# A change to a kernel

A Trainium2 kernel in Tile. Each change is traced through the code before it is run; then its result is given, and at the end why.

## The inputs

From the reference program:

~~~python
D_MODEL = 1024
BATCH = 1
SEQ = 128
DEPTH = 2
DEC_BATCH = 1
DEC_SEQ = 512
PAST_LEN = 128
GRID_W = 64
N_EVEN = (DEPTH + 1) // 2
N_ODD = DEPTH // 2
N_MOD = 9
D_FF = 2816
EPS = 1e-6
CONV_CH = D_MODEL // 2
CONV_W = 31
HG_HEADS = 4
HG_KDIM = 128
HG_VDIM = 128
HG_WIDTH = HG_HEADS * HG_KDIM
HG_CHUNK = 64
EVEN_IN = 2 * CONV_CH + 5 * HG_WIDTH
EVEN_MIX = CONV_CH + HG_HEADS * HG_VDIM
N_HEADS = 16
N_KV_HEADS = 4
HEAD_DIM = 64
GROUP = N_HEADS // N_KV_HEADS
WINDOW = 128
BLOCK = 128
ODD_IN = (N_HEADS + 2 * N_KV_HEADS) * HEAD_DIM
ROPE_AX = HEAD_DIM // 2
ROPE_BASE = 10000.0
kernel_name = 'hybrid_diffusion_conv_hgrn2_swa_step'
F32 = jnp.float32
_drawn_inputs = setup_inputs
def setup_inputs(seed: int = 0) -> dict:
    key = jax.random.key(seed)
    ks = jax.random.split(key, 26)
    nrm = lambda k, shape, s: jax.random.normal(k, shape, F32) * s
    return {
        'x_prompt': nrm(ks[0], (BATCH, SEQ, D_MODEL), 1.0),
        'x_sample': nrm(ks[1], (DEC_BATCH, DEC_SEQ, D_MODEL), 1.0),
        'c': nrm(ks[2], (DEC_BATCH, D_MODEL), 1.0),
        'state_hgrn': nrm(ks[3], (DEC_BATCH, N_EVEN, 2, HG_HEADS, HG_KDIM, HG_VDIM), 0.5),
        'cache_k': nrm(ks[4], (DEC_BATCH, N_ODD, PAST_LEN, N_KV_HEADS, HEAD_DIM), 1.0),
        'cache_v': nrm(ks[5], (DEC_BATCH, N_ODD, PAST_LEN, N_KV_HEADS, HEAD_DIM), 1.0),
        'c_ctx': nrm(ks[6], (D_MODEL,), 1.0),
        'w_mod': nrm(ks[7], (DEPTH, D_MODEL, N_MOD * D_MODEL), 0.5 * D_MODEL ** -0.5),
        'b_mod': nrm(ks[8], (DEPTH, N_MOD * D_MODEL), 0.02),
        'norm_g': 1.0 + nrm(ks[9], (DEPTH, 3, D_MODEL), 0.05),
        'ffn_w_in': nrm(ks[10], (DEPTH, 2, D_MODEL, 2 * D_FF), D_MODEL ** -0.5),
        'ffn_w_out': nrm(ks[11], (DEPTH, 2, D_FF, D_MODEL), D_FF ** -0.5),
        'ev_w_in': nrm(ks[12], (N_EVEN, D_MODEL, EVEN_IN), D_MODEL ** -0.5),
        'ev_w_out': nrm(ks[13], (N_EVEN, EVEN_MIX, D_MODEL), EVEN_MIX ** -0.5),
        'conv_w': nrm(ks[14], (N_EVEN, CONV_W, CONV_CH), CONV_W ** -0.5),
        'conv_b': nrm(ks[15], (N_EVEN, CONV_CH), 0.02),
        'conv_ln_g': 1.0 + nrm(ks[16], (N_EVEN, CONV_CH), 0.05),
        'conv_ln_b': nrm(ks[17], (N_EVEN, CONV_CH), 0.02),
        'hg_lb_raw': nrm(ks[18], (2, DEPTH + 1, HG_WIDTH), 0.5),
        'hg_norm_g': 1.0 + nrm(ks[19], (N_EVEN, HG_VDIM), 0.05),
        'od_w_in': nrm(ks[20], (N_ODD, D_MODEL, ODD_IN), D_MODEL ** -0.5),
        'od_w_out': nrm(ks[21], (N_ODD, N_HEADS * HEAD_DIM, D_MODEL), (N_HEADS * HEAD_DIM) ** -0.5),
        'q_norm_g': 1.0 + nrm(ks[22], (N_ODD, HEAD_DIM), 0.05),
        'k_norm_g': 1.0 + nrm(ks[23], (N_ODD, HEAD_DIM), 0.05),
        'sinks': nrm(ks[24], (N_ODD, N_HEADS), 0.5),
    }
def setup_inputs(seed=0):
    import zlib
    import numpy as np
    out = dict(_drawn_inputs(seed))
    spreads = {}
    factors = {'state_hgrn': 8.0,
     'cache_k': 4.079,
     'cache_v': 3.157,
     'conv_b': 8.0,
     'conv_ln_g': 6.819,
     'conv_ln_b': 8.0,
     'hg_norm_g': 7.774,
     'q_norm_g': 8.0,
     'sinks': 64.0}
    for name, (base, spread) in spreads.items():
        noise = np.random.default_rng([zlib.crc32(name.encode()), seed]).standard_normal(out[name].shape)
        drawn = base * np.exp(spread * noise) if base else spread * noise
        out[name] = __import__('jax').numpy.asarray(drawn.astype(out[name].dtype))
    for name, factor in factors.items():
        out[name] = (out[name] * factor).astype(out[name].dtype)
    return out
~~~

## The kernel

This version passes the check below. Parts that the changes do not touch are left out, as marked.

~~~python
import collections
from contextlib import ExitStack
import concourse.bass as bass
import concourse.tile as tile
from concourse import mybir
from concourse._compat import with_exitstack
F32 = mybir.dt.float32
F32R = mybir.dt.float32r
I32 = mybir.dt.int32
U8 = mybir.dt.uint8
AF = mybir.ActivationFunctionType
ALU = mybir.AluOpType
AX = mybir.AxisListType
P = 128
D = 1024
KD = D // P
TP, TS = 128, 512
T = TP + TS
CH = 384
CHUNKS = ((CH, T - CH), (0, CH))
DFF = 2816
HALVES = ((320, 320), (0, 320))
HW = 320
PARTS = ((0, 6), (6, 6), (12, 6), (18, 4))
HEADS = 4
LEVELS = 7
NB = T // P
CONV_W = 31
N_PAIRS, N_SLOTS, N_WIDE = 16, 18, 6
WIDE, WIDE_ROOM = T + 45, 704
AHEAD = 400
FIRST = 100000
PE_TICKS = 0.32
TAILS = {6: (3, 2), 4: (4, 3), 2: (7, 6)}
PLAIN, EARLY, FIRST_TWO = 2, 2, 2
IN_SHARE = 0.4
POST_AHEAD = 200
KEPT = 10
APART = {6: 2, 4: 3, 2: 4}
SKIP = 2
ODD_START = (1, 1, 0, 0)
LAG, GROUPS = 1, (1, 2, 1)
STEP, NORM_STEP = 2800, 3500
SPLIT_AHEAD = 100
EPS = 1e-6
EVEN_ORDER = "b0 a0 a1 q0 s0 c1 g0 q1 d0 s1 c2 g1 c3 n0 q2 d1 s2 v1 g2 q3 d2 s3 g3 x0 e0 m06 d3 m68".split()
NEG = -1.0e30
R_COND, R_BMOD, R_NG, R_CB, R_CG, R_CLB, R_LB, R_HG, R_QK, R_CW = 0, 16, 160, 208, 212, 216, 220, 244, 245, 247
N_ROWS = 371
def segments(c0, n):
    out = []
    if c0 < TP:
        out.append((c0, min(TP, c0 + n) - c0, 0))
    s = max(c0, TP)
    if c0 + n > s:
        out.append((s, c0 + n - s, 1))
    return out
def cut(n):
    return CHUNKS if n % 3 == 1 else HALVES
def blocks(c0, w):
    return [min(t, c0 + w - P) for t in range(c0, c0 + w, P)]
def run(steps):
    for _ in steps:
        pass
class Trunk:
    def __init__(self, ctx, tc, i, o):
        self.tc, self.nc, self.i, self.o = tc, tc.nc, i, o
        pool = lambda name, bufs: ctx.enter_context(tc.tile_pool(name=name, bufs=bufs))
# ... lines 69 to 73 left out
        self.stp.tile([P, 48], F32, name="pad", bufs=1)
# ... lines 75 to 77 left out
        self.held = {}
        self.tmp = pool("tmp", 3)
        self.small = pool("small", 2)
        self.psum = ctx.enter_context(tc.tile_pool(name="psum", bufs=1, space=bass.MemoryType.PSUM))
        self.fillers, self.points = [], []
        self.upcoming, self.ready, self.mod_acc = [], {}, {}
        self.scans, self.norm = [], []
        self.hhi, self.hlo = [None] * KD, [None] * KD
        self.full, self.B, self.operand = {}, {}, []
        self.banks(6, 0, 1)
    def pair(self, name, dtype=F32):
        assert name not in self.held, name
        j = self.free_pairs.pop(0)
        self.held[name] = ("pair", j)
        return self.slots.tile([P, 2, T], dtype, tag=f"pair{j}", name=name)
    def two(self, name, dtype):
        if self.free_pairs:
            t = self.pair(name, dtype)
            return t[:, 0], t[:, 1]
        self.held[name] = ("two", None)
        return self.slot(f"{name}hi", dtype), self.slot(f"{name}lo", dtype)
    def slot(self, name, dtype=F32, n=T):
        assert name not in self.held, name
        if n > T:
            j = next(j for j in self.free_slots if j < N_WIDE)
            self.free_slots.remove(j)
            self.held[name] = ("slot", j)
            return self.slots.tile([P, WIDE_ROOM], dtype, tag=f"slot{j}", name=name)[:, :n]
        never = float("inf")
        halves = [x for x in self.halves if x[2] == dtype]
        age = {"half": self.freed["half", halves[0][0], halves[0][1]] if halves else never,
               "slot": self.freed["slot", self.free_slots[0]] if self.free_slots else never,
               "pair": self.freed["pair", self.free_pairs[0]] if self.free_pairs else never}
        order = ("slot", "half", "pair")
        if self.spread_out:
            order = sorted(order, key=age.get) if dtype == F32 else ("slot", "half", "pair")
            if dtype == F32 and len(self.free_slots) <= KEPT:
                order = sorted(("half", "pair"), key=age.get) + ["slot"]
        kind = next(k for k in order if age[k] < never)
        if kind == "slot":
            j = next((j for j in self.free_slots if j >= N_WIDE and not self.spread_out), self.free_slots[0])
            self.free_slots.remove(j)
            self.held[name] = ("slot", j)
            return self.slots.tile([P, WIDE_ROOM if j < N_WIDE else T], dtype, tag=f"slot{j}", name=name)[:, :n]
        if kind == "half":
            half = halves[0]
            self.halves.remove(half)
        else:
            j = self.free_pairs.pop(0)
            t = self.slots.tile([P, 2, T], dtype, tag=f"pair{j}", name=name)
            half = (j, 0, dtype, t)
            self.halves.append((j, 1, dtype, t))
            self.freed["half", j, 1] = self.freed["pair", j]
        self.held[name] = ("half", half)
        return half[3][:, half[1], :n]
    def free(self, *names):
        for name in names:
            kind, j = self.held.pop(name)
            if kind == "two":
                self.free(f"{name}hi", f"{name}lo")
                continue
            if kind == "all":
                self.free(*j)
                continue
            self.clock += 1
            if kind == "half":
                self.halves.append(j)
                self.freed["half", j[0], j[1]] = self.clock
                kind, j = "pair", j[0]
                both = [x for x in self.halves if x[0] == j]
                if len(both) < 2:
                    continue
                self.halves = [x for x in self.halves if x[0] != j]
            self.freed[kind, j] = self.clock
            (self.free_slots if kind == "slot" else self.free_pairs).append(j)
    def banks(self, n_mm, n_acc=0, n_mod=0):
        n_aux = 8 - n_mm - n_acc - n_mod
        self.bank, b = {}, 0
        for kind, n in (("mod", n_mod), ("mm", n_mm), ("acc", n_acc), ("aux", n_aux)):
            self.bank[kind] = list(range(b, b + n))
            b += n
    def ps(self, kind, name):
        ring = self.bank[kind]
        ring.append(ring.pop(0))
        return self.psum.tile([P, 512], F32, tag=f"bank{ring[-1]}", name=name)
    def mm(self, name):
        return self.ps("mm", name)
    def aux(self, name):
        return self.ps("aux", name)
    def fill(self, n=1):
        for _ in range(n):
            if self.fillers:
                self.fillers.pop(0)()
    def plan(self, n, shares):
        total, at, done = sum(shares), 0.0, 0
        self.points = []
        for share in shares:
            at += share
            upto = min(n, int(n * at / total + 0.999))
            self.points.append(upto - done)
            done = upto
    def point(self):
        if self.points:
            self.fill(self.points.pop(0))
    def constants(self):
        nc, c, i = self.nc, self.const, self.i
        self.ident = c.tile([P, P], F32, name="ident")
        nc.sync.dma_start(out=self.ident, in_=i["ident"])
        self.one = c.tile([P, 1], F32, name="one")
        nc.gpsimd.memset(self.one, 1.0)
        self.zero = c.tile([P, 1], F32, name="zero")
        nc.gpsimd.memset(self.zero, 0.0)
        self.eps = c.tile([P, 1], F32, name="eps")
        nc.gpsimd.memset(self.eps, EPS)
        self.eps5 = c.tile([P, 1], F32, name="eps5")
        nc.gpsimd.memset(self.eps5, 1e-5)
        self.ones_d = c.tile([P, 1], F32, name="ones_d")
        nc.gpsimd.memset(self.ones_d, 1.0 / D)
        self.ones_v = c.tile([P, 1], F32, name="ones_v")
        nc.gpsimd.memset(self.ones_v, 1.0 / P)
        self.ones_c = c.tile([P, P], F32, name="ones_c")
        nc.gpsimd.memset(self.ones_c, 1.0 / 512)
        self.bones = c.tile([P, 2], F32, name="bones")
# ... lines 201 to 203 left out
        self.vecs = c.tile([P, 3 * P], F32, name="vecs")
        self.cond = c.tile([P, KD, 2], F32, name="cond")
        self.pick = c.tile([P, 33], F32, name="pick")
        self.modv = [c.tile([P, 9, KD, 2], F32, name=f"modv{l}") for l in range(2)]
        self.modA = c.tile([P, 6, KD, 2], F32, name="modA")
        self.modG = c.tile([P, 6, KD, 2], F32, name="modG")
    def vec_block(self, b):
        nc = self.nc
        n = min(P, N_ROWS - b * P)
        vr = self.slot(f"vr{b}", n=P)
        nc.sync.dma_start(out=vr[0:n, :], in_=self.i["vecs"][b * P:b * P + n, :])
        ps = self.aux(f"vps{b}")
        nc.tensor.transpose(ps[:, 0:n], vr[0:n, :], self.ident[0:n, 0:n])
        nc.scalar.copy(out=self.vecs[:, b * P:b * P + n], in_=ps[:, 0:n])
        self.free(f"vr{b}")
    def load_x(self):
        nc, i = self.nc, self.i
        self.xt = self.xp.tile([P, KD, T], F32, name="x")
# ... lines 222 to 232 left out
    def transpose_x(self, rows):
        nc = self.nc
        sums = self.small.tile([P, 16], F32, tag="rs", name="xsum", bufs=4)
        for b in range(NB):
            for h in range(2):
                sq = self.tmp.tile([P, 512], F32, tag="tmp", name="xsq")
                nc.scalar.activation(out=sq, in_=rows[b][h], func=AF.Square,
                                     accum_out=sums[:, h * NB + b:h * NB + b + 1])
                ps = self.mm(f"xps{b}_{h}")
                for j in range(4):
                    nc.tensor.transpose(ps[:, j * P:(j + 1) * P], rows[b][h][:, j * P:(j + 1) * P], self.ident)
                nc.vector.tensor_copy(self.xt[:, h * 4:h * 4 + 4, b * P:(b + 1) * P],
                                      ps.rearrange("p (j t) -> p j t", t=P))
                self.free(f"xr{b}_{h}")
        r = self.small.tile([P, 16], F32, tag="rs", name="r_x", bufs=4)
        r = r[:, 0:NB]
        nc.vector.tensor_tensor(out=r, in0=sums[:, 0:NB], in1=sums[:, NB:2 * NB], op=ALU.add)
        nc.scalar.activation(out=r, in_=r, func=AF.Sqrt, scale=1.0 / D, bias=self.eps)
        nc.vector.reciprocal(out=r, in_=r)
        pb = []
        for c, (c0, w) in enumerate(HALVES):
            pb.append(self.ps("acc", f"nb0_{c}"))
            for b in range(NB):
                t0, t1 = max(b * P, c0), min(b * P + P, c0 + w)
                if t0 < t1:
                    self.spread(r[:, b:b + 1], pb[c][:, t0 - c0:t1 - c0], t0 - b * P)
        return pb
    def conditions(self):
        nc = self.nc
        self.cond32 = self.slot("cond32", n=KD * 32).rearrange("p (k c) -> p k c", c=32)
        nc.gpsimd.memset(self.cond32, 0.0)
        nc.gpsimd.memset(self.pick, 0.0)
        nc.gpsimd.memset(self.pick[:, 1:2], 1.0)
        for c in range(2):
            for out in (self.cond32, self.cond):
                nc.scalar.activation(out=out[:, :, c], in_=self.vecs[:, R_COND + c * KD:R_COND + (c + 1) * KD],
                                     func=AF.Silu)
    def mod_piece(self, l, slot, q):
        nc = self.nc
        ps = self.aux(f"mps{l}_{slot}_{q}")
        for kh in range(2):
            raw = self.load_w(self.i["w_mod"][l, kh * 512:(kh + 1) * 512, slot * D + q * 256:slot * D + (q + 1) * 256],
                              f"wm{l}_{slot}_{q}_{kh}")
            for j in range(4):
                nc.tensor.matmul(ps[32 * j:32 * j + 32, 0:256], lhsT=self.cond32[:, kh * 4 + j, :], rhs=raw[:, j, :],
                                 start=(kh == 0), stop=(kh == 1), tile_position=(0, 32 * j), skip_group_check=True)
        sb = self.tmp.tile([P, 512], F32, tag="tmp", name=f"msb{l}_{slot}_{q}")[:, 0:256]
        nc.scalar.copy(out=sb, in_=ps[:, 0:256])
        for t in range(2):
            nc.tensor.transpose(ps[:, 256 + t * P:256 + (t + 1) * P], sb[:, t * P:(t + 1) * P], self.ident)
        ks = slice(2 * q, 2 * q + 2)
        nc.vector.tensor_reduce(out=self.modv[l][:, slot, ks, :],
                                in_=ps[:, 256:512].rearrange("p (t j c) -> p t c j", j=4, c=32)[:, :, 0:2, :],
                                axis=AX.X, op=ALU.add)
        self.mod_use(l, slot, ks)
    def mod_step(self, l, slot, k):
        nc = self.nc
        if k == 0:
            self.mod_acc[l, slot] = [[self.slot(f"ma{slot}_{c}_{j}", n=512) for j in range(2)] for c in range(2)]
        w = self.load_w(self.i["w_mod"][l, k * P:(k + 1) * P, slot * D:(slot + 1) * D], f"wm{l}_{slot}_{k}")
        for c in range(2):
            for j in range(2):
                acc, part = self.mod_acc[l, slot][c][j], w[:, 0, j * 512:(j + 1) * 512]
                col = self.cond[:, k, c:c + 1]
                if k == 0:
                    nc.vector.tensor_scalar(out=acc, in0=part, scalar1=col, scalar2=None, op0=ALU.mult)
                else:
                    nc.vector.scalar_tensor_tensor(out=acc, in0=part, scalar=col, in1=acc, op0=ALU.mult, op1=ALU.add)
    def mod_sum(self, l, slot):
        nc = self.nc
        ps = self.ps("mod", f"mps{l}_{slot}")
        acc = self.mod_acc.pop((l, slot))
        for c in range(2):
            for j in range(4):
                nc.tensor.matmul(ps[32 * j:32 * j + 32, 0:256], lhsT=self.pick[:, 1 - c:33 - c],
                                 rhs=acc[c][j // 2][:, (j % 2) * 256:(j % 2 + 1) * 256],
                                 start=(c == 0), stop=(c == 1), tile_position=(0, 32 * j), skip_group_check=True)
        self.free(*[f"ma{slot}_{c}_{j}" for c in range(2) for j in range(2)])
        sb = self.tmp.tile([P, 512], F32, tag="tmp", name=f"msb{l}_{slot}")[:, 0:256]
        nc.scalar.copy(out=sb, in_=ps[:, 0:256])
        for t in range(2):
            nc.tensor.transpose(ps[:, 256 + t * P:256 + (t + 1) * P], sb[:, t * P:(t + 1) * P], self.ident)
        src = ps[:, 256:512].rearrange("p (t j c) -> p j t c", j=4, c=32)[:, :, :, 0:2]
        nc.vector.tensor_copy(self.modv[l][:, slot].rearrange("p (j t) c -> p j t c", t=2), src)
        self.mod_use(l, slot, slice(0, KD))
    def mod_use(self, l, slot, ks):
        nc = self.nc
        m = self.modv[l][:, slot, ks, :]
        nk = ks.stop - ks.start
        wide = lambda r: (self.vecs[:, r + ks.start:r + ks.stop].rearrange("p (k o) -> p k o", o=1)
                          .to_broadcast([P, nk, 2]))
        nc.vector.tensor_tensor(out=m, in0=m, in1=wide(R_BMOD + l * 72 + slot * KD), op=ALU.add)
        i, kind = divmod(slot, 3)
        n = l * 3 + i
        if kind == 1:
            nc.vector.scalar_tensor_tensor(out=self.modA[:, n, ks], in0=m, scalar=1.0, in1=wide(R_NG + n * KD),
                                           op0=ALU.add, op1=ALU.mult)
        if kind == 2:
            nc.vector.tensor_scalar(out=self.modG[:, n, ks], in0=m, scalar1=(1.0 if i == 1 else 0.5), scalar2=None,
                                    op0=ALU.mult)
    def mod_slot(self, l, slot):
        return [(lambda k=k: self.mod_step(l, slot, k)) for k in range(KD)] + [lambda: self.mod_sum(l, slot)]
    def square_into(self, k, c0, n, c):
        nc = self.nc
        if k == 0:
            if c == 0:
                self.acc, self.accs = self.slot("acc"), []
            nc.scalar.activation(out=self.acc[:, c0:c0 + n], in_=self.X[0][:, c0:c0 + n], func=AF.Square)
            return
        if k >= KD - self.apart:
            if c == 0:
                self.accs.append(self.slot(f"apart{k}"))
            a = self.accs[k - KD + self.apart]
            nc.scalar.activation(out=a[:, c0:c0 + n], in_=self.X[k][:, c0:c0 + n], func=AF.Square)
            return
        sq = self.tmp.tile([P, 512], F32, tag="tmp", name="sq")
        nc.scalar.activation(out=sq[:, 0:n], in_=self.X[k][:, c0:c0 + n], func=AF.Square)
        nc.gpsimd.tensor_tensor(out=self.acc[:, c0:c0 + n], in0=self.acc[:, c0:c0 + n], in1=sq[:, 0:n], op=ALU.add)
    def rstd(self, sq_tiles, blocks, scale_col, eps, name, eng=None):
        nc = self.nc
        ps = self.aux(f"rs_{name}")
        m = len(blocks)
        for j, t0 in enumerate(blocks):
            for a, (s, s0) in enumerate(sq_tiles):
                nc.tensor.matmul(ps[:, j:j + 1], lhsT=s[:, t0 - s0:t0 - s0 + P], rhs=scale_col,
                                 start=(a == 0), stop=(a == len(sq_tiles) - 1), skip_group_check=True)
        r = self.small.tile([P, 16], F32, tag="rs", name=f"r_{name}", bufs=4)
# ... lines 360 to 366 left out
    def inv_root(self, r, x, scale, name, eng=None):
        nc = self.nc
        eng = eng or nc.gpsimd
        a = self.small.tile([P, 3, 12], F32, tag="root", name=f"root_{name}", bufs=1)[:, :, 0:x.shape[1]]
        y, t, u = a[:, 0], a[:, 1], a[:, 2]
        tt = lambda out, a, b: eng.tensor_tensor(out=out, in0=a, in1=b, op=ALU.mult)
        nc.vector.tensor_scalar(out=y.bitcast(I32), in0=x.bitcast(I32), scalar1=-0.5, scalar2=float(0x5F1FFFF9),
                                op0=ALU.mult, op1=ALU.add)
        def add_times(out, a, c, b):
            if eng is nc.vector:
                eng.scalar_tensor_tensor(out=out, in0=a, scalar=c, in1=b, op0=ALU.add, op1=ALU.mult)
            else:
                eng.tensor_scalar(out=a, in0=a, scalar1=c, scalar2=None, op0=ALU.add)
                tt(out, a, b)
        tt(t, y, y)
# ... lines 382 to 390 left out
    def spread(self, col, out, first=0):
        n = out.shape[1]
        if n == P:
            self.nc.tensor.transpose(out, col.to_broadcast([P, P]), self.ident)
        else:
            self.nc.tensor.matmul(out, lhsT=col.to_broadcast([P, P]), rhs=self.ident[:, first:first + n], start=True,
                                  stop=True, skip_group_check=True)
    def norm_stats(self, n, c):
        c0, w = cut(n)[c]
        starts = blocks(c0, w)
        r = self.rstd([(a, 0) for a in (self.acc, *self.accs)], starts, self.ones_d, self.eps, f"n{n}_{c}")
        pb = self.mm(f"nb{n}_{c}")
        done = c0
        for j, t0 in enumerate(starts):
            self.spread(r[:, j:j + 1], pb[:, done - c0:t0 + P - c0], done - t0)
            done = t0 + P
        if c == 1:
            self.free("acc", *[f"apart{k}" for k in range(KD - self.apart, KD)])
        return pb
    def norm_apply(self, n, c, pb, ks):
# ... lines 411 to 413 left out
        for k in ks:
            if c == 0:
                self.hhi[k], self.hlo[k] = self.two(f"h{k}", F32R)
            t = self.tmp.tile([P, 512], F32, tag="tmp", name="nt")
            for s0, sn, g in segments(c0, w):
                a = slice(s0 - c0, s0 - c0 + sn)
                b = slice(s0, s0 + sn)
                nc.vector.scalar_tensor_tensor(out=t[:, a], in0=self.X[k][:, b], scalar=self.modA[:, n, k, g:g + 1],
                                               in1=pb[:, a], op0=ALU.mult, op1=ALU.mult)
# ... lines 423 to 426 left out
    def norm_chunk(self, n, c):
        self.norm_part(n, c, self.norm_stats(n, c), range(KD))
    def norm_part(self, n, c, pb, ks):
        if n % 3 == 1:
            self.norm_apply(n, c, pb, ks)
        else:
            for q in range(ks.start // 2, ks.stop // 2):
                self.norm_pair(n, c, pb, q)
# ... lines 435 to 459 left out
    def parts(self, name, q, src):
        hi, lo = (self.slot(f"{name}{p}{q}", F32R) for p in ("hi", "lo"))
        view = lambda a: a.rearrange("p (c t) -> p c t", t=HW)
        self.split_x(src, view(hi), view(lo))
        self.operand += [f"{name}hi{q}", f"{name}lo{q}"]
        return [(hi[:, c * HW:(c + 1) * HW], lo[:, c * HW:(c + 1) * HW]) for c in range(2)]
    def norm_sums(self, q):
        nc = self.nc
        flat = self.full[q]
        f = flat.rearrange("p (c t) -> p c t", t=HW)
        t = self.slot(f"t13_{q}"), self.slot(f"t24_{q}")
        nc.vector.tensor_tensor(out=t[0], in0=flat[:, HW:3 * HW], in1=flat[:, 0:2 * HW], op=ALU.subtract)
        nc.gpsimd.tensor_tensor(out=t[1][:, 0:HW], in0=t[0][:, HW:], in1=f[:, 0], op=ALU.add)
        nc.gpsimd.tensor_tensor(out=t[1][:, HW:], in0=f[:, 3], in1=t[1][:, 0:HW], op=ALU.subtract)
        view = lambda a: a.rearrange("p (c t) -> p c t", t=HW)
        self.B["T1", q], self.B["T3", q] = self.parts("tc", q, view(t[0]))
        self.B["T2", q], self.B["T4", q] = self.parts("td", q, view(t[1]))
        self.free(f"hf{q}", f"t13_{q}", f"t24_{q}")
    def free_operand(self):
        self.free(*self.operand)
        self.operand = []
    def free_h(self):
        self.free(*[f"h{k}" for k in range(KD)])
    def load_w(self, ap, name):
        nk, w = ap.shape[0] // P, ap.shape[1]
        with self.tc.high_priority(offset=AHEAD):
            raw = self.rawp.tile([P, KD * P], F32, tag="raw", name=f"raw_{name}")[:, 0:nk * w]
            raw = raw.rearrange("p (k m) -> p k m", m=w)
            self.nc.sync.dma_start(out=raw, in_=ap.rearrange("(k p) m -> p k m", p=P))
        return raw
    def split_w(self, raw, name):
        nc = self.nc
        nk, w = raw.shape[1:]
        with self.tc.high_priority(offset=SPLIT_AHEAD):
            hi, lo = (self.wp.tile([P, KD * P], F32R, tag="w", name=f"w{t}_{name}")[:, 0:nk * w]
                      .rearrange("p (k m) -> p k m", m=w) for t in ("hi", "lo"))
            self.split_x(raw, hi, lo)
        return [hi[:, k] for k in range(nk)], [lo[:, k] for k in range(nk)]
    def split_w_slots(self, raw, name):
# ... lines 499 to 501 left out
        with self.tc.high_priority(offset=AHEAD):
            def slot():
                names.append(f"{name}_{len(names)}")
                return view(self.slot(names[-1], F32R))
# ... lines 506 to 511 left out
            if rest > 2:
                runs.append((a, rest, slot(), slot()))
            elif rest:
                t = slot()
                runs.append((a, rest, t, t[:, rest:]))
# ... lines 517 to 522 left out
    def split_x(self, src, hi, lo):
        nc = self.nc
        nc.scalar.copy(out=hi, in_=src)
        nc.vector.tensor_tensor(out=lo, in0=src, in1=hi.bitcast(F32), op=ALU.subtract)
    def product(self, *args):
        run(self.product_steps(*args))
    def product_steps(self, ps, w, x, c0, n):
        nc = self.nc
        (whi, wlo), (xhi, xlo) = w, x
        nk = len(xhi)
        for k in range(nk):
            terms = ((whi, xhi), (whi, xlo), (wlo, xhi))
            for j, (a, b) in enumerate(terms):
                self.last_mm = nc.tensor.matmul(ps, lhsT=a[k], rhs=b[k][:, c0:c0 + n],
                                                start=(k == 0 and j == 0), stop=(k == nk - 1 and j == 2))
            yield
    def ffn_first(self, l, which, j):
        w = self.i["ffn_w_in"][l, which]
        return [(w[:, o + j * P:o + (j + 1) * P], f"w{nm}{l}{which}_{j}") for nm, o in (("g", 0), ("u", DFF))]
    def prefetch(self):
        for ap, name in self.upcoming:
            self.ready[name] = self.split_w_slots(self.load_w(ap, name), name)
        self.upcoming = []
    def weights(self, ap, name):
        return self.ready.get(name) or self.split_w(self.load_w(ap, name), name)
    def done(self, name):
        if self.ready.pop(name, None):
            self.free(name)
    def ffn(self, l, which, n, last):
        w_out = self.i["ffn_w_out"][l, which]
        pairs = {}
        mm = self.bank["mm"]
        ring = {"b": mm[0:3], "c": mm[3:5], "a": mm[5:6]}
        g = {}
        def bank(kind, name):
            ring[kind].append(ring[kind].pop(0))
            return self.psum.tile([P, 512], F32, tag=f"bank{ring[kind][-1]}", name=name)[:, 0:HW]
        def do(j, i):
            p = pairs.setdefault(j, dict(done=set()))
            for r, nm in enumerate(("gate", "up")):
                if nm not in p and (r == 0 or i not in (1, 2)):
                    p[nm] = self.load_w(*self.ffn_first(l, which, j)[r])
            self.strassen(p, j, i, bank, g)
        plain = EARLY if n == 0 else PLAIN
        order = [(j, c) for j in range(plain) for c in range(2)]
        if n:
            order.sort(key=lambda x: x[1])
        weights = {}
        for j, c in order:
            if j not in weights:
                weights[j] = [(self.weights(*x), x[1]) for x in self.ffn_first(l, which, j)]
            self.plain_pair(j, c, weights[j], g)
        self.free(*[f"b12_{q}" for q in range(4)])
# ... lines 576 to 581 left out
                js = js[plain:]
                first = js[:FIRST_TWO]
                jobs += [(j, i) for j in first for i in (1, 2)]
                jobs += [(first[0], i) for i in (5, 6, 3, 7)]
                for j, nxt in zip(first, first[1:]):
                    jobs += [(nxt, 5), (j, 4), (nxt, 6), (nxt, 3), (nxt, 7)]
                nxt = js[FIRST_TWO]
                jobs += [(nxt, 1), (first[-1], 4)] + [(nxt, i) for i in (5, 6, 2, 7, 3, 4)]
                js = js[FIRST_TWO + 1:]
            jobs += [(j, i) for j in js for i in (1, 5, 6, 2, 7, 3, 4)]
            ends[len(jobs)] = part
        self.points = self.points[plain:]
        for at, (j, i) in enumerate(jobs):
            do(j, i)
            if i == 4:
                self.point()
                if (l, which, j) in self.pieces:
                    self.mod_piece(*self.pieces.pop((l, which, j)))
                    if not self.pieces:
                        self.free("cond32")
            if at + 1 in ends:
                part = ends[at + 1]
                f0, fn = PARTS[part]
                if part == len(PARTS) - 1:
                    self.free_operand()
                js = range(f0, f0 + fn)
                run(self.project_out(w_out[f0 * P:(f0 + fn) * P, :], [g[j][0] for j in js], [g[j][1] for j in js], n,
                                     final=(part == len(PARTS) - 1), last=last))
                self.free(*[f"g{j}" for j in js])
        if not last:
            self.norm_chunk(n + 1, 1)
    def plain_pair(self, j, c, w, g):
        nc = self.nc
        banks = []
        x = [[self.B[b, q][part] for b in (("11", "21"), ("12", "22"))[c] for q in range(4)] for part in range(2)]
        for (hi, lo), name in w:
            ps = self.mm("pp")[:, :HW]
            for i, k in enumerate((0, 1, 4, 5, 2, 3, 6, 7)):
                for t, (a, b) in enumerate(((hi, x[0]), (hi, x[1]), (lo, x[0]))):
                    nc.tensor.matmul(ps, lhsT=a[k], rhs=b[k], start=(i == 0 and t == 0), stop=(i == KD - 1 and t == 2))
            banks.append(ps)
            if c == 1:
                self.done(name)
        s = self.stp.tile([P, HW], F32, tag="st", name="sil")
# ... lines 626 to 628 left out
    def strassen(self, p, j, i, bank, g):
# ... lines 630 to 633 left out
        def summed(name, x, y, op):
            t = self.slot(f"{name}_{j}", n=512).rearrange("p (k m) -> p k m", m=P)
            nc.vector.tensor_tensor(out=t, in0=x, in1=y, op=op)
            p[name] = t
            return t
        with self.tc.high_priority(offset=SPLIT_AHEAD):
            if i == 5:
                src = summed("S1", a21, a22, ALU.add)
            elif i == 6:
                src = summed("S2", p["S1"], a11, ALU.subtract)
            elif i == 7:
                src = summed("S3", a11, a21, ALU.subtract)
            elif i == 3:
                src = summed("S4", a12, p["S2"], ALU.subtract)
            else:
                src = a11 if i == 1 else a12 if i == 2 else a22
            w = self.wp.tile([P, KD * P], F32R, tag="w", name=f"ws{i}_{j}").rearrange("p (k m) -> p k m", m=P)
            self.split_x(src, w[:, 0:4], w[:, 4:8])
            if i == 6:
                self.free(f"S1_{j}")
            elif i == 7:
                self.free(f"S3_{j}")
            elif i == 3:
                self.free(f"S2_{j}", f"S4_{j}")
        kind = {1: "b", 6: "b", 7: "b", 4: "b", 5: "c", 3: "c", 2: "a"}[i]
        if i in (1, 5, 2):
            p[kind] = bank(kind, f"p{kind}")
        ps = p[kind]
        x = {1: "11", 2: "21", 3: "22", 4: "T4", 5: "T1", 6: "T2", 7: "T3"}[i]
        for k in range(4):
            xhi, xlo = self.B[x, k]
            for t, (a, b) in enumerate(((w[:, k], xhi), (w[:, k], xlo), (w[:, 4 + k], xhi))):
                nc.tensor.matmul(ps, lhsT=a, rhs=b, start=(i in (1, 5, 2) and k == 0 and t == 0),
                                 stop=(k == 3 and t == 2), skip_group_check=True)
        with self.tc.high_priority(offset=POST_AHEAD):
            if i in (1, 5, 6):
                p[i] = t = self.stp.tile([P, HW], F32, tag="st", name=f"st{i}")
                nc.scalar.copy(out=t, in_=ps)
            elif i == 4:
                nc.vector.tensor_tensor(out=p[1], in0=p[1], in1=ps, op=ALU.mult)
                self.hidden(g, j, 0, p[1])
            else:
                t = p[{2: 1, 7: 5, 3: 6}[i]]
                nc.vector.tensor_tensor(out=t, in0=t, in1=ps, op=ALU.add)
                if i != 7:
                    nc.scalar.activation(out=t, in_=t, func=AF.Silu)
                if i == 3 and 7 in p["done"] or i == 7 and 3 in p["done"]:
                    nc.vector.tensor_tensor(out=p[6], in0=p[6], in1=p[5], op=ALU.mult)
                    self.hidden(g, j, 1, p[6])
        p["done"].add(i)
    def hidden(self, g, j, c, s):
        if j not in g:
            g[j] = self.two(f"g{j}", F32R)
        hi, lo = g[j]
        t0 = HALVES[c][0]
        self.split_x(s, hi[:, t0:t0 + HW], lo[:, t0:t0 + HW])
    def project_out(self, w, xhi, xlo, n, final, last=False):
        nc = self.nc
        def weights(m, slotted=False):
            raw = self.load_w(w[:, m * P:(m + 1) * P], f"o{n}_{m}")
            return (self.split_w_slots if slotted else self.split_w)(raw, f"o{n}_{m}")
# ... lines 695 to 737 left out
    def root_table(self, after):
        r = self.small.tile([P, 16], F32, tag="rs", name="root", bufs=4)
        self.nc.scalar.activation(out=r[:, 0:1], in_=after, func=AF.Sqrt, scale=0.0, bias=self.eps)
# ... lines 741 to 756 left out
    def project(self, w_ap, name, fine=False):
        w = self.weights(w_ap, name)
        for t0, n in CHUNKS:
            ps = self.mm(f"pj_{name}")[:, :n]
            for _ in self.product_steps(ps, w, (self.hhi, self.hlo), t0, n):
                if fine:
                    yield
            self.pe_time += n * 3 * KD * PE_TICKS
            yield ps, t0, n
        self.done(name)
        self.dve_time += 1130
# ... lines 768 to 785 left out
    def even_constants(self):
        nc, c, i = self.nc, self.const, self.i
        self.masks = c.tile([P, LEVELS, P], U8, name="masks")
# ... lines 789 to 794 left out
        lb = c.tile([P, 2, HEADS], F32, name="lb")
        m = self.small.tile([P, 2, HEADS], F32, tag="lbm", name="lbm")
        e = self.small.tile([P, 2, 3, HEADS], F32, tag="lbe", name="lbe")
# ... lines 798 to 806 left out
        self.lb_mid, self.lb_half = (c.tile([P, 2, HEADS], F32, name=f"lb_{n}") for n in ("mid", "half"))
# ... lines 808 to 819 left out
        def gate(ps, t0, n):
            nc.scalar.activation(out=sg[:, t0:t0 + n], in_=ps, func=AF.Tanh, scale=0.5)
            self.tick()
        def value(ps, t0, n):
            for s0, sn, g in segments(t0, n):
                d0 = s0 + 15 * (1 + g)
                self.front(nc.vector.scalar_tensor_tensor(out=x[:, d0:d0 + sn], in0=sg[:, s0:s0 + sn], scalar=1.0,
                                                          in1=ps[:, s0 - t0:s0 - t0 + sn], op0=ALU.add,
                                                          op1=ALU.mult), sn)
            self.tick()
# ... lines 830 to 839 left out
        def tap(j):
            if j == 0:
                nc.vector.tensor_scalar(out=y, in0=x[:, 0:T + 15], scalar1=col(0),
                                        scalar2=self.vecs[:, R_CB + ct:R_CB + ct + 1], op0=ALU.mult, op1=ALU.add)
            else:
                nc.vector.scalar_tensor_tensor(out=y, in0=x[:, j:j + T + 15], scalar=col(j), in1=y,
                                               op0=ALU.mult, op1=ALU.add)
            if j == CONV_W - 1:
                self.free(f"pad{ct}")
        self.taps += [(lambda j=j: tap(j)) for j in range(CONV_W)]
    def front(self, ins, n):
        self.marker = ins
        self.dve_time += n + 60
    def background(self, last=False):
        if not self.taps:
            return
        with self.tc.issue_after(self.marker.ins):
            while self.taps and (last or self.dve_time < self.pe_time):
                self.taps.pop(0)()
                self.dve_time += T + 75
    def tick(self):
        if self.scans and self.pe_time - self.stepped >= STEP:
            self.stepped = self.pe_time
            self.step(self.scans)
        if self.norm and not self.taps and self.pe_time - self.norm_stepped >= NORM_STEP:
            self.norm_stepped = self.pe_time
            self.step(self.norm)
        self.background()
    def step(self, jobs):
        with self.tc.issue_after(self.last_mm.ins):
            if next(jobs[0][1], self) is self:
                jobs.pop(0)
    def drain(self, jobs, last):
        while any(x[0] <= last for x in jobs):
            self.step(jobs)
# ... lines 875 to 917 left out
        for ps, t0, n in self.project(wq, f"q{h}"):
# ... lines 919 to 930 left out
    def hgrn_gate(self, h, w):
        gs = self.slot(f"gs{h}")
        for ps, t0, n in self.project(w[:, 3072 + h * P:3072 + (h + 1) * P], f"g{h}"):
            self.nc.scalar.activation(out=gs[:, t0:t0 + n], in_=ps, func=AF.Silu)
            self.tick()
        return gs
    def hgrn_scan(self, h, qf, gates):
# ... lines 938 to 946 left out
        A = self.slot(f"A{h}")
# ... lines 948 to 950 left out
        for b0, nb in runs:
# ... lines 952 to 960 left out
        for lv in range(LEVELS):
            w = 1 << lv
            n = T // (2 * w)
            def mixed(a, b0, nb):
                at = a[:, 0, 2 * w * b0:]
                return bass.AP(at.tensor, at.offset, [at.ap[0], [2 * w, nb], [T + w, 2], [1, w]])
# ... lines 967 to 1037 left out
        for b0, nb in ((0, 1), (1, 4)):
# ... lines 1039 to 1063 left out
    def even_mixer(self, n):
# ... lines 1065 to 1072 left out
        names = [f"cy{c}" for c in range(4)] + [f"og{h}" for h in range(HEADS)]
        def values(c2):
            self.v += [self.slot(f"v{h}") for h in (2 * c2, 2 * c2 + 1)]
            c0 = 1024 + 3 * 512 + c2 * 256
            return self.project_tokens(w[:, c0:c0 + 256],
                                lambda b: [(self.v[2 * c2 + t][:, b * P:(b + 1) * P], t * P, P) for t in range(2)],
                                f"v{c2}")
# ... lines 1080 to 1111 left out
    def mix_out(self, w, n, k0, k1, names):
        hi, lo = zip(*[self.two(f"m{k}", F32R) for k in range(k0, k1)])
        for k in range(k0, k1):
            self.split_x(self.mix[k], hi[k - k0], lo[k - k0])
            self.free(names[k])
        yield from self.project_out(w[k0 * P:k1 * P, :], hi, lo, n, final=(k1 == KD))
        self.free(*[f"m{k}" for k in range(k0, k1)])
        if k1 == KD:
            self.norm_chunk(n + 1, 1)
    def odd_constants(self):
        nc, c, i = self.nc, self.const, self.i
        self.sink = c.tile([P, 16], F32, name="sink")
        nc.sync.dma_start(out=self.sink, in_=i["sinks"].to_broadcast([P, 16]))
        self.nsink = c.tile([P, 16], F32, name="nsink")
        nc.vector.tensor_scalar(out=self.nsink, in0=self.sink, scalar1=-1.0, scalar2=None, op0=ALU.mult)
    def rope(self, x, name):
        nc = self.nc
        s = x[:, TP:T]
        sw = self.slot(f"sw_{name}", n=TS)
        nc.vector.stream_shuffle(out=sw, in_=s, mask=[(p + 16) % 32 for p in range(32)])
        nc.vector.tensor_tensor(out=sw, in0=sw, in1=self.sin, op=ALU.mult)
        nc.gpsimd.tensor_tensor(out=s, in0=s, in1=self.cos, op=ALU.mult)
        nc.vector.tensor_tensor(out=s, in0=s, in1=sw, op=ALU.add)
        self.free(f"sw_{name}")
    def odd_tables(self):
        nc = self.nc
        self.band = self.pair("band").rearrange("p d t -> p (d t)")[:, 0:768]
        nc.sync.dma_start(out=self.band, in_=self.i["band"])
        self.cos, self.sin = self.slot("cos", n=TS), self.slot("sin", n=TS)
        nc.sync.dma_start(out=self.cos, in_=self.i["cos"])
        nc.sync.dma_start(out=self.sin, in_=self.i["sin"])
    def odd_values(self, w):
        nc, o = self.nc, self.o
        pairs = [self.slot(f"av{j}", n=512) for j in range(3)]
        self.v = [pairs[b // 2][:, (b % 2) * 256:(b % 2 + 1) * 256] for b in range(6)]
        nc.sync.dma_start(out=self.v[5], in_=self.i["cache_v"][0, 0].rearrange("s g d -> s (g d)"))
        yield from self.project_tokens(w[:, 1280:1536], lambda b: [(self.v[b], 0, 256)], "ov")
        nc.sync.dma_start(out=o["new_v"][0, 0].rearrange("s g d -> s (g d)"), in_=self.v[0])
    def odd_keys(self, w, i, fine=False):
# ... lines 1151 to 1154 left out
        r = self.small.tile([P, 16], F32, tag="rs", name=f"hr_k{i}", bufs=4)
# ... lines 1156 to 1200 left out
    def head_squares(self, ps, t0, n, r, name):
        nc = self.nc
        sq = self.tmp.tile([P, 512], F32, tag="tmp", name=f"sq_{name}")
        nc.scalar.activation(out=sq[:, 0:n], in_=ps, func=AF.Square)
        pr = self.aux(f"hr_{name}_{t0}")
        b0, nb = t0 // P, n // P
        for b in range(nb):
            nc.tensor.matmul(pr[:, 2 * b:2 * b + 2], lhsT=sq[:, b * P:(b + 1) * P], rhs=self.bones, start=True, stop=True)
        rr = r[:, 2 * b0:2 * (b0 + nb)]
        nc.scalar.activation(out=rr, in_=pr[:, 0:2 * nb], func=AF.Identity, bias=self.eps)
    def odd_queries(self, w, i):
        nc = self.nc
        qg = self.slot(f"qg{i}")
        r = self.small.tile([P, 16], F32, tag="rs", name=f"hr_q{i}", bufs=4)
# ... lines 1215 to 1232 left out
    UNITS = ((-1, 128, 256, (0,)), (0, 384, 384, (1, 2, 5)), (0, 512, 128, (1, 2, 5, 3)),
             (128, 512, 128, (2, 5, 3, 4)), (256, 384, 0, (5, 3, 4)))
    def attend_scores(self, i, b):
# ... lines 1236 to 1238 left out
        if b == 0:
            self.st[i] = self.small.tile([P, 3, 2 * NB], F32, tag="st8", name=f"st8_{i}")
# ... lines 1241 to 1267 left out
    def attend_turn(self, i, b):
        nc = self.nc
        kn = self.UNITS[b][1]
        for e in range(2):
            s = self.sc[2 * i + e, b]
            pt = self.aux(f"pt{2 * i + e}_{b}")
            for j in range(kn // P):
                nc.tensor.transpose(pt[:, j * P:(j + 1) * P], s[:, j * P:(j + 1) * P], self.ident)
            if e:
                nc.scalar.copy(out=s[:, 0:kn], in_=pt[:, 0:kn])
            else:
                nc.vector.tensor_copy(s[:, 0:kn], pt[:, 0:kn])
# ... lines 1280 to 1312 left out
    def odd_mixer(self, n):
        w = self.i["od_w_in"][0]
        self.mix, self.keys, self.q, self.st, self.sc = [None] * KD, {}, {}, {}, {}
        self.spread_out, self.divided = True, 0
        self.odd_tables()
# ... lines 1318 to 1326 left out
        def rest():
            for i in range(2, KD):
                if i == 4:
                    yield from self.odd_keys(w, 1, True)
                yield from self.odd_queries(w, i)
            self.free_h()
            self.free("cos", "sin")
            while self.divided < KD // 2:
                yield
            yield from self.mix_out(self.i["od_w_out"][0], n, 0, KD // 2, names)
        fill = rest()
        def step(f, t, groups):
            if 0 <= t < KD * NB:
                with self.tc.issue_after(self.last_mm.ins):
                    f(*divmod(t, NB))
            for _ in range(groups):
                next(fill, None)
        for t in range(-LAG, KD * NB + 2):
            step(self.attend_scores, t + LAG, GROUPS[0])
            step(self.attend_turn, t, GROUPS[1])
            step(self.attend_values, t - 1, GROUPS[2])
            if t > NB and t % NB == 1:
                step(lambda i, b: self.attend_sums(i), t - 2, 0)
        run(fill)
        self.banks(6, 0, 1)
        self.spread_out = False
        self.free("av0", "av1", "av2", "band")
        run(self.mix_out(self.i["od_w_out"][0], n, KD // 2, KD, names))
    def run(self):
        with self.tc.high_priority(offset=FIRST):
            self.constants()
            self.vec_block(0)
            self.conditions()
            self.vec_block(1)
            rows = self.load_x()
        self.bank = {"mm": [1, 2, 3, 4], "acc": [5, 6], "aux": [0, 7]}
        pb = self.transpose_x(rows)
        for q in (0, 2, 1, 3):
            for s in (1, 0):
                self.mod_piece(0, s, q)
            if q == 0:
                for t in range(EARLY):
                    self.upcoming += self.ffn_first(0, 0, t)
                self.prefetch()
            for k in (2 * q, 2 * q + 1):
                for c in range(2):
                    self.norm_pair(0, c, pb[c], k % 4, (k // 4 * 4,))
        self.banks(6, 0, 1)
        slots = lambda l, which: [f for s in which for f in self.mod_slot(l, s)]
        pieces = [((0, 0), (0, 2)), ((0, 1), (0, 8)), ((1, 0), (1, 2))]
        self.pieces = {(*at, j + 2): (*what, j) for at, what in pieces for j in range(4)}
        shares = [x for part, (f0, fn) in enumerate(PARTS) for x in
                  [IN_SHARE if f0 + j > 3 else 0.0 for j in range(fn)] + [1.0] * (KD if part < len(PARTS) - 1 else KD - TAILS[fn][0])]
        for l, which, mods in ((0, 0, [(0, (4, 3, 5, 7, 6))]), (0, 1, [(1, (1, 0, 4, 3))]),
                               (1, 0, [(1, (5, 7, 6, 8))]), (1, 1, [])):
            for ml, ms in mods:
                self.fillers += slots(ml, ms)
            if (l, which) == (0, 0):
                self.fillers.append(lambda: (self.vec_block(2), self.even_constants(), self.odd_constants()))
            self.plan(len(self.fillers), shares)
            if (l, which) == (0, 0):
                w = self.i["ev_w_in"][0]
                self.upcoming = [(w[:, c:c + P], nm) for c, nm in ((512, "cg0"), (0, "ca0"))]
            if (l, which) == (1, 0):
                self.upcoming = [(self.i["od_w_in"][0][:, 1024:1024 + P], "ok0")]
            if (l, which) == (0, 1):
                self.upcoming = self.ffn_first(1, 0, 0)
            if (l, which) == (1, 1):
                self.banks(6)
            self.ffn(l, which, 3 * l + 2 * which, (l, which) == (1, 1))
            if which == 0:
                self.upcoming = self.ffn_first(l, 1, 0)
                (self.even_mixer, self.odd_mixer)[l](3 * l + 1)
@with_exitstack
def trunk_kernel(ctx: ExitStack, tc: tile.TileContext, ins, outs):
    Trunk(ctx, tc, ins, outs).run()
_PASS = ["x_prompt", "x_sample", "state_hgrn", "cache_k", "cache_v", "w_mod", "ffn_w_in", "ffn_w_out", "ev_w_in",
         "ev_w_out", "od_w_in", "od_w_out", "sinks"]
_OUTS = {"y_prompt": (1, 128, 1024), "y_sample": (1, 512, 1024), "new_state": (1, 1, 2, 4, 128, 128),
         "new_k": (1, 1, 128, 4, 64), "new_v": (1, 1, 128, 4, 64)}
def _constants():
# ... lines 1408 to 1410 left out
    inv = np.float32(10000.0) ** (-np.arange(0, 32, 2, dtype=np.float32) / np.float32(32))
    pos = np.where((p % 64 < 32)[:, None], (t // 64)[None, :], (t % 64)[None, :]).astype(np.float32)
    ang = pos * inv[p % 16][:, None]
    sign = np.where(p % 32 < 16, -1.0, 1.0).astype(np.float32)[:, None]
    band = np.zeros((128, 6, 128), np.float32)
    qi, kj = p[:, None], p[None, :]
    band[:, 1] = np.where(kj >= qi, 0.0, NEG)
    band[:, 4] = np.where(kj <= qi, 0.0, NEG)
    masks = np.zeros((128, LEVELS, 128), np.float32)
    for lv in range(LEVELS):
        blk = p >> lv
        masks[:, lv] = (blk[:, None] ^ 1) == blk[None, :]
    return {"ident": np.eye(128, dtype=np.float32), "cos": np.cos(ang).astype(np.float32),
            "sin": (np.sin(ang) * sign).astype(np.float32), "band": band.reshape(128, 768), "masks": masks}
def _arrays(inputs):
    import numpy as np
    a = {n: np.ascontiguousarray(inputs[n]) for n in _PASS}
    r = lambda n: np.asarray(inputs[n]).reshape(-1, 128)
    rows = [r("c_ctx"), r("c"), r("b_mod"), r("norm_g"), r("conv_b"), r("conv_ln_g"), r("conv_ln_b"), r("hg_lb_raw"),
            r("hg_norm_g")]
    rows += [np.tile(np.asarray(inputs[n]).reshape(1, 64), (1, 2)) for n in ("q_norm_g", "k_norm_g")]
    rows.append(r("conv_w"))
    a["vecs"] = np.ascontiguousarray(np.concatenate(rows))
    a.update(_constants())
    return a
def kernel(**inputs):
    import concourse.bacc as bacc
    from concourse.bass_utils import run_bass_kernel_spmd
    arrays = _arrays(inputs)
    nc = bacc.Bacc("TRN2", target_bir_lowering=False, num_devices=1)
    ins = {n: nc.dram_tensor(f"in_{n}", a.shape, mybir.dt.from_np(a.dtype), kind="ExternalInput").ap()
           for n, a in arrays.items()}
    outs = {n: nc.dram_tensor(f"out_{n}", s, F32, kind="ExternalOutput").ap() for n, s in _OUTS.items()}
    with tile.TileContext(nc) as tc:
        trunk_kernel(tc, ins, outs)
    res = run_bass_kernel_spmd(nc, [{f"in_{n}": a for n, a in arrays.items()}], core_ids=[0]).results[0]
    return tuple(res[f"out_{n}"] for n in _OUTS)
~~~

## The check

Each version is built for the chip and then run in the instruction-level simulator with its race detector on. The run must end, and the outputs must be finite and agree with the reference within bounds. A version can fail by a data race, a semaphore race, a deadlock, NaN or inf, wrong values, a read of memory that it has not written, or a refusal by the build. The simulator fills memory that was never written with NaN and refuses most reads of bytes that still belong to an earlier tile. Tile gives a tile its slot at its first write; tiles of one tag take their slots in the order in which the code first writes them, while other ready work may be reordered; a deadlock over slots is found when the kernel is built.

## Change 1, to the kernel above

~~~diff
--- before.py
+++ after.py
@@ -43,7 +43,7 @@
 STEP, NORM_STEP = 2800, 3500
 SPLIT_AHEAD = 100
 EPS = 1e-6
-EVEN_ORDER = "b0 a0 a1 q0 s0 c1 g0 q1 d0 s1 c2 g1 c3 n0 q2 d1 s2 v1 g2 q3 d2 s3 g3 x0 e0 m06 d3 m68".split()
+EVEN_ORDER = "b0 a0 a1 q0 s0 c1 g0 q1 d0 s1 c2 g1 c3 n0 q2 d1 s2 v1 g2 q3 g3 d2 s3 x0 e0 m06 d3 m68".split()
 NEG = -1.0e30
 R_COND, R_BMOD, R_NG, R_CB, R_CG, R_CLB, R_LB, R_HG, R_QK, R_CW = 0, 16, 160, 208, 212, 216, 220, 244, 245, 247
 N_ROWS = 371
@@ -278,6 +278,9 @@
                                  start=(kh == 0), stop=(kh == 1), tile_position=(0, 32 * j), skip_group_check=True)
         sb = self.tmp.tile([P, 512], F32, tag="tmp", name=f"msb{l}_{slot}_{q}")[:, 0:256]
         nc.scalar.copy(out=sb, in_=ps[:, 0:256])
+        return lambda: self.mod_turn(l, slot, q, ps, sb)
+    def mod_turn(self, l, slot, q, ps, sb):
+        nc = self.nc
         for t in range(2):
             nc.tensor.transpose(ps[:, 256 + t * P:256 + (t + 1) * P], sb[:, t * P:(t + 1) * P], self.ident)
         ks = slice(2 * q, 2 * q + 2)
@@ -308,12 +311,17 @@
                                  rhs=acc[c][j // 2][:, (j % 2) * 256:(j % 2 + 1) * 256],
                                  start=(c == 0), stop=(c == 1), tile_position=(0, 32 * j), skip_group_check=True)
         self.free(*[f"ma{slot}_{c}_{j}" for c in range(2) for j in range(2)])
-        sb = self.tmp.tile([P, 512], F32, tag="tmp", name=f"msb{l}_{slot}")[:, 0:256]
+        sb = self.slot(f"msb{l}_{slot}", n=256)
         nc.scalar.copy(out=sb, in_=ps[:, 0:256])
+        self.mod_acc[l, slot] = ps, sb
+    def mod_last(self, l, slot):
+        nc = self.nc
+        ps, sb = self.mod_acc.pop((l, slot))
         for t in range(2):
             nc.tensor.transpose(ps[:, 256 + t * P:256 + (t + 1) * P], sb[:, t * P:(t + 1) * P], self.ident)
         src = ps[:, 256:512].rearrange("p (t j c) -> p j t c", j=4, c=32)[:, :, :, 0:2]
         nc.vector.tensor_copy(self.modv[l][:, slot].rearrange("p (j t) c -> p j t c", t=2), src)
+        self.free(f"msb{l}_{slot}")
         self.mod_use(l, slot, slice(0, KD))
     def mod_use(self, l, slot, ks):
         nc = self.nc
@@ -331,7 +339,8 @@
             nc.vector.tensor_scalar(out=self.modG[:, n, ks], in0=m, scalar1=(1.0 if i == 1 else 0.5), scalar2=None,
                                     op0=ALU.mult)
     def mod_slot(self, l, slot):
-        return [(lambda k=k: self.mod_step(l, slot, k)) for k in range(KD)] + [lambda: self.mod_sum(l, slot)]
+        return ([(lambda k=k: self.mod_step(l, slot, k)) for k in range(KD)]
+                + [lambda: self.mod_sum(l, slot), lambda: self.mod_last(l, slot)])
     def square_into(self, k, c0, n, c):
         nc = self.nc
         if k == 0:
@@ -591,14 +600,18 @@
             jobs += [(j, i) for j in js for i in (1, 5, 6, 2, 7, 3, 4)]
             ends[len(jobs)] = part
         self.points = self.points[plain:]
+        turn = None
         for at, (j, i) in enumerate(jobs):
             do(j, i)
             if i == 4:
                 self.point()
                 if (l, which, j) in self.pieces:
-                    self.mod_piece(*self.pieces.pop((l, which, j)))
+                    turn = self.mod_piece(*self.pieces.pop((l, which, j)))
                     if not self.pieces:
                         self.free("cond32")
+            elif turn and i == 6:
+                turn()
+                turn = None
             if at + 1 in ends:
                 part = ends[at + 1]
                 f0, fn = PARTS[part]
@@ -1363,7 +1376,7 @@
         pb = self.transpose_x(rows)
         for q in (0, 2, 1, 3):
             for s in (1, 0):
-                self.mod_piece(0, s, q)
+                self.mod_piece(0, s, q)()
             if q == 0:
                 for t in range(EARLY):
                     self.upcoming += self.ffn_first(0, 0, t)
~~~

### Trace

1. The diff, in order.
 - `EVEN_ORDER`: `g3` moves from after `s3` to before `d2`, touching the time at which slot `gs3` is taken and the `mm` banks of `hgrn_gate`.
 - `mod_piece`: after the copy into `sb` (tag `tmp`, 3 buffers) it returns a closure. The two transposes into columns 256:512 of the aux bank, the reduce into `modv` and `mod_use` move into `mod_turn`.
 - `mod_sum`: `sb` becomes a slot `msb{l}_{slot}`; `ps` and `sb` are kept in `mod_acc`. A new `mod_last` does the transposes, the copy, the free and `mod_use`.
 - `mod_slot`: 10 fillers per slot in place of 9.
 - `ffn`: `turn` is set after a job with `i == 4` and called after the next job with `i == 6`.
 - `run`: `self.mod_piece(0, s, q)()` calls the closure at once.

2. `run` hunk. The call is made immediately, so for each q the columns `2 * q` and `2 * q + 1` of `modv[0]` slots 0 and 1 have their writer before the `norm_pair(0, ...)` calls that read them, as before. `cond32` is read only by the matmuls inside `mod_piece`. This closes.

3. `mod_slot` with `mod_sum` and `mod_last`. For l=0 and slots (4,3,5,7,6) there are 50 fillers plus the constants one, 51 in all. `plan(len(self.fillers), shares)` scales by the new length, so the count adapts, and `upto` reaches 51 at the last share. `mod_sum` pops the four accumulators under `(l, slot)` and then stores the pair under the same key; `mod_last` pops it. Fillers leave the list in order, so the next slot's `k == 0` comes after `mod_last`.

4. Memory of `mod_sum`. It frees four `ma` slots before asking for one `msb` slot of 256 columns, so a slot exists. `self.slot(...)[:, :n]` is F32 `[P, 256]` in SBUF, legal for `nc.scalar.copy` as output and for the transpose as input. The bank is the single `mod` bank 0 under `banks(6, 0, 1)`. Its next `self.ps("mod", ...)` is in the next slot's `mod_sum`, after `mod_last` has read it. Could `banks(6)` remap bank 0 while it is held? It is called when (1,1) begins, after the fillers of (1,0) have been planned to run out. The last planned point lies inside `ffn`. This closes.

5. `mod_last` ordering against its consumers. The norm n=1 needs slots 4 (for `modA[:, 1]`) and 3 (its shift), the first 20 of 51 fillers; they are read from the end of the final part on. This closes.

6. The deferred `mod_piece` closure. `self.pieces` maps `(*at, j + 2)` to `(*what, j)`: for `at=(0,0)` the pieces q=0..3 of slot (0,2) run at j=2,3,4,5. Part 0 is `(0, 6)`, with `plain = 2`, so js = 2..5. Its jobs by hand: (2,1)(2,2)(3,1)(3,2)(2,5)(2,6)(2,3)(2,7)(3,5)(2,4)(3,6)(3,3)(3,7)(4,1)(3,4)(4,5)(4,6)(4,2)(4,7)(4,3)(4,4)(5,1)(5,5)(5,6)(5,2)(5,7)(5,3)(5,4).

7. First trips. (2,4) sets `turn` for q=0; the next job (3,6) calls it. (3,4) sets q=1; (4,6) calls it. (4,4) sets q=2; (5,6) calls it. Each earlier closure is consumed before the next is set, so none is overwritten, and the lambda binds its own parameters. The aux ring is one bank, 8-6-0-1 = 1, bank 7. Strassen jobs take banks from `ring`, cut from the `mm` list, so bank 7 stays with the piece.

8. Last trip of part 0. (5,4) sets `turn` for q=3. The branch `elif turn and i == 6` is not taken. In the same iteration `at + 1 in ends` holds, since `ends[len(jobs)] = part` is recorded after the job list whose last entry is (5,4). Therefore `run(self.project_out(...))` for part 0 is traced now. The pending closure is called only after (6,6), in part 1.

9. What does q=3 write, and who needs it? `ks = slice(6, 8)`. `mod_use(0, 2, ks)`: `divmod(2, 3)` gives i=0, kind=2, n=0, so it writes `self.modG[:, 0, 6:8]`. That is the residual gate of the first FFN, for output blocks 6 and 7. The printed lines write `modG` only in `mod_use`, and slot (0,2) is not in the filler list (4,3,5,7,6). Nothing else can fill those columns first.

10. Does `project_out` of part 0 read them? Its body is partly left out. It gets `n`, works per output block `m` over 8 blocks, and is run for each part. The parts' sums must be added to x under the gate; no tile that would collect ungated sums over the parts is printed in `ffn`. The old placement, pieces at j=2..5 ending exactly before part 0's projection, fits a gate needed there. On that reading m=6 and m=7 of part 0 use `modG[:, 0, 6:8, g]` before its writer is traced. Tile takes dependencies from traced order, so the later write becomes a write after a read and does not repair it.

11. What do those bytes hold? `modG` is a constant tile `[P, 6, KD, 2]`, already written at `[:, 0, 0:6]`, so it has its slot and the range belongs to it. Columns 6:8 of n=0 are fresh, and never-written memory is filled with NaN. As a gate, NaN multiplies the projection and enters `X[6]` and `X[7]`, then every norm and every output. This is a certain failure on any schedule.

12. The same placement repeats for `(0,1)` with slot (0,8) and for `(1,0)` with slot (1,2), at j=5; those come later.

13. The `tmp` ring during the wait. `sb` of q=3 holds one of three buffers through the projection. `mod_sum` no longer takes `tmp`. Whether the non-final projection takes `tmp` tiles is left out. The transposes need only `sb` and bank 7, so no cycle is visible. `vec_block(2)`, which takes bank 7, sits in the last filler of (0,0), long after part 0.

14. `cond32` is freed when `pieces` is empty, with the matmuls that read it already traced and the closure not reading it. This closes.

15. `EVEN_ORDER`. `g3` precedes `s3` both in need and in the new order; `gs3` is held through `d2`, one more slot for a short while. The dispatch in `even_mixer` is left out. This runs after the first FFN, so it is met later than step 11 in any case.

16. Weighing: slot, bank and key handling of the filler path hold. The piece at j=5 crosses the end of part 0, so the gate columns 6:8 are read unwritten. Since the tile owns those bytes and they hold the NaN fill, the forecast is NaN on the way to x and the outputs, rather than a refusal over another tile's bytes. The doubt left is the unprinted body of `project_out`, and whether the unwritten read is itself what gets reported.

Verdict before the run: it produces NaN or inf (chance of passing: 7 in 100).

### Result

The version read memory that it had not written, or went out of bounds.

~~~text
RuntimeError: Attempt to read data for sbuf tensor modG_109 (id: 21) accessed memory that's uninitialized
~~~

## Trying a fix

Steps 8 to 11 found it. The message's `modG_109` is the tile `modG`, and its unwritten bytes are the gate columns 6:8 of n=0, left to the closure set at (5,4). The repair must run a pending closure before each part's `project_out`; step 12's repeats need it too.

~~~diff
--- before.py
+++ after.py
@@ -610,5 +610,5 @@
                     if not self.pieces:
                         self.free("cond32")
-            elif turn and i == 6:
+            if turn and (i == 6 or at + 1 in ends):
                 turn()
                 turn = None
~~~

The closure set at (5,4) now runs in the same iteration, before `project_out`, so all eight gate blocks have their writer first, for slots (0,2), (0,8) and (1,2) alike. The other three closures of each slot stay deferred to a job with `i == 6`. No tile or bank is added. The build had already gone through with the new slots and order. A second fault hidden in the moved `g3` or in `mod_last` remains possible, but the printed lines show none. Chance of passing: 88 in 100.

The patched version passed the check.

The run confirms that calling the pending closure at the end of part 0 cures the fault; the patched version was not run on a chip. It gives up the deferral of the q=3 piece alone, in all three slots. The message gives no columns. That they are 6:8 rests on the patch, which moves only the closures of q=3, and these write only `ks = slice(6, 8)`; that n=0 is the one reported rests on the order of the code.

## Why change 1 failed

The rule comes from the message and from the code's order: a tile's bytes need a writer traced before the reader, since dependencies follow traced order. Before the change, `mod_piece` went on to `mod_use` within the same call, so every gate column was written before the part's projection was traced. If the left-out body of `project_out` uses `modG` as the gate, as step 10 reads it, a chip would scale part 0's share of output blocks 6 and 7 by whatever the SBUF bytes held, so it would be harmed too (not run).

The trace in hindsight. Steps 8 to 10 decided it, by carrying q=3 past the end of part 0, but the predicted failure kind was wrong: the run stopped at the read itself. Step 11's "enters `X[6]` and `X[7]`, then every norm and every output" is false: the simulator refused the read first. Step 16's forecast of "NaN on the way to x and the outputs" errs likewise. It was right that no refusal over another tile's bytes would come, and its closing doubt named this very report.

Step 15's "held through `d2`" is short: the new order is `g3 d2 s3`, so it is held through `s3` too; its "in need" has no support, since the kernel that passes has `s3 g3` in that order. Step 10 rested on the left-out body of `project_out`; the result settles that `modG` is read unwritten, and the patch that passed settles that the missing writer was the closure of q=3. The repeats in step 12 are closed in the patched version by the same line.

To carry over. When part of a producer is deferred to a later loop trip, follow the last deferred item past the point where its consumer is traced. The simulator reports most reads of a tile's never-written bytes as uninitialized, so do not count on the fill value to travel on as NaN.
